# A change to a kernel

A Trainium2 kernel in raw Bass. Each change is traced through the code before it is run; then its result is given, and at the end why.

## The inputs

From the reference program:

~~~python
D_MODEL = 1024
BATCH = 1
SEQ = 256
DEPTH = 2
ATT_HEADS = 8
ATT_HEAD_DIM = 64
ATT_V_DIM = 2 * ATT_HEAD_DIM
ROPE_DIM = ATT_HEAD_DIM // 4
ROPE_THETA = 500000.0
Q_BLOCK = 128
SSM_INNER = 2 * D_MODEL
SSM_HEAD_DIM = 64
SSM_HEADS = SSM_INNER // SSM_HEAD_DIM
SSM_GROUPS = 8
SSM_STATE = 128
SSM_CONV = 5
SSM_CHUNK = 128
DT_MIN = 0.001
DT_MAX = 0.1
PEER_HEADS = 8
PEER_KEYS = 128
PEER_EXPERTS = PEER_KEYS * PEER_KEYS
PEER_KEY_DIM = 256
PEER_HALF = PEER_KEY_DIM // 2
PEER_TOPK = 16
PEER_BLOCK = 128
RMS_EPS = 1e-6
Q_COLS = ATT_HEADS * 2 * ATT_HEAD_DIM
K_COLS = ATT_HEADS * 2 * ATT_HEAD_DIM
V_COLS = ATT_HEADS * ATT_V_DIM
Z_COLS = SSM_INNER
XBC_COLS = SSM_INNER + 2 * SSM_GROUPS * SSM_STATE
DT_COLS = 2 * SSM_HEADS
GATE_COLS = 2 * D_MODEL
IN_COLS = Q_COLS + K_COLS + V_COLS + Z_COLS + XBC_COLS + DT_COLS + GATE_COLS
kernel_name = "hybrid_diffattn_ssd_peer_encoder"
~~~

The reference program's inputs, by name, type and shape:

~~~text
x: float32 [1, 256, 1024]
positions: int32 [1, 256]
norm1_g: float32 [2, 1024]
w_in: float32 [2, 1024, 11328]
gate_b: float32 [2, 2048]
diff_lam: float32 [2, 4, 64]
subln_g: float32 [2, 128]
w_att_br: float32 [2, 1024, 1024]
conv_w: float32 [2, 5, 4096]
conv_b: float32 [2, 4096]
dt_bias: float32 [2, 2, 32]
a_log: float32 [2, 2, 32]
d_skip: float32 [2, 32]
ssm_norm_g: float32 [2, 2048]
w_ssm_br: float32 [2, 2048, 1024]
w_out: float32 [2, 1024, 1024]
norm2_g: float32 [2, 1024]
peer_wq: float32 [2, 1024, 2048]
peer_keys: float32 [2, 8, 2, 128, 128]
peer_u: float32 [2, 16384, 1024]
peer_v: float32 [2, 16384, 1024]
final_g: float32 [1024]
~~~

## The kernel

This version passes the check below. Parts that the changes do not touch are left out, as marked.

~~~python
import math
from contextlib import ExitStack
import numpy as np
import concourse.bass as bass
from concourse import mybir
F32 = mybir.dt.float32
U32 = mybir.dt.uint32
I32 = mybir.dt.int32
ALU = mybir.AluOpType
ACT = mybir.ActivationFunctionType
AX = mybir.AxisListType
DEPTH, SEQ, DM = 2, 256, 1024
P = 128
TB = SEQ // P
KD = DM // P
HEADS, HD, VD = 8, 64, 128
ROPE = HD // 4
THETA = 500000.0
INNER, SH, SP_, GROUPS, STATE, CONV = 2048, 32, 64, 8, 128, 5
HPG = SH // GROUPS
XT = INNER // P
NXBC = (INNER + 2 * GROUPS * STATE) // P
PH, PK, TOPK = 8, 128, 16
EXPERTS = PK * PK
SLOTS = PH * TOPK
EPS = 1e-6
# ... lines 27 to 43 stand in the diff
    _at += _s
NPAR = _at
CONST_SIZES = [("ident", P), ("tri_le", P), ("tri_ge", P), ("ones", P), ("prot", P), ("iota", TOPK), ("freq", 1)]
CONST = {}
# ... lines 48 to 50 left out
    _at += _s
NCONST = _at
PAIR = 2
# ... lines 54 to 60 stand in the diff
    def __init__(self, sem, per_layer):
        self.sem, self.per_layer = sem, per_layer
    def at(self, layer, n):
        return layer * self.per_layer + n
class Steps:
    def __init__(self, eng, count, layer):
        self.eng, self.count, self.layer, self.n = eng, count, layer, 0
    def do(self, ins):
        self.n += 1
        ins.then_inc(self.count.sem, 1)
    def wait(self):
        self.eng.wait_ge(self.count.sem, self.count.at(self.layer, self.n))
def bc(ap, axis, n):
    shape = list(ap.shape)
    shape.insert(axis, n)
    return ap.unsqueeze(axis).broadcast_to(shape)
def encoder_kernel(nc, x, positions, consts, params, w_stream, w_dt, keys_t, norm2_rows, final_row,
                   peer_uv, out):
    with ExitStack() as ctx:
# ... lines 80 to 82 left out
        def place(at, name, shape, dt=F32):
            size = int(np.prod(shape[1:])) * 4
            assert at + size <= end, (name, at + size, end)
            return nc.alloc_sbuf_tensor_at(name, shape, dt, offset=at), (at + size + 31) // 32 * 32
# ... lines 87 to 110 left out
        def const(name):
            return cst[:, CONST[name][0]:CONST[name][1]]
# ... lines 113 to 119 left out
        at = arena
        xbc, at = place(at, "xbc", [P, NXBC, SEQ])
        qk, at = place(at, "qk", [P, 2 * HEADS, SEQ])
        x_fwd, _ = place(at - 2 * HEADS * SEQ * 4, "x_fwd", [P, TB, INNER])
        attT, _ = place(at, "attT", [P, KD, SEQ])
        x_bwd, _ = place(at, "x_bwd", [P, TB, INNER])
        v_tok, at = place(at + KD * SEQ * 4, "v_tok", [P, TB, DM])
        zT, at = place(at, "zT", [P, XT, SEQ])
        gateT, at = place(at, "gateT", [P, 2 * KD, SEQ])
        temps = at
        m_mat, at = place(at, "m_mat", [P, 2, 6, HPG, P])
        cbm, at = place(at, "cbm", [P, 2, 6, P])
        fbuf, at = place(at, "fbuf", [P, 3, HPG, TB, P])
        dt_v, at = place(at, "dt_v", [P, TB, 2 * SH])
        a_v, at = place(at, "a_v", [P, TB, 2 * SH])
        f_col, at = place(at, "f_col", [P, TB, 2 * SH])
        off_b, at = place(at, "off_b", [P, 2 * SH])
        sp, at2 = place(temps + 16384, "sp", [P, 6, TB * 2 * SH])
        c_tmp, at2 = place(at2, "c_tmp", [P, 2, 2, SEQ])
        xn, _ = place(temps, "xn", [P, TB, DM])
# ... lines 140 to 144 left out
        y_sq2, _ = place(temps, "y_sq2", [P, 2, 2, SEQ])
        r_bc, _ = place(temps + 8192, "r_bc", [P, SEQ])
        trig, _ = place(temps, "trig", [P, 4, SEQ])
        pos_i, _ = place(temps + 8192, "pos_i", [P, SEQ], I32)
        o_view = fbuf[:, 0:2].rearrange("p n r b l -> p (n r b l)").rearrange("p (b h e) -> p b h e", b=TB, h=HEADS)
        cs_rows, _ = place(temps + 20480, "cs_rows", [P, TB, P])
        at = arena
        ring, at = place(at, "ring", [P, RING, 2 * DM])
        out1, _ = place(arena + 6 * 2 * DM * 4, "out1", [P, 4096])
# ... lines 154 to 160 stand in the diff
        eq, _ = place(at, "eq", [P, 2, TOPK, TOPK])
        cand, at = place(at, "cand", [P, 2, TOPK, TOPK])
        vals, at = place(at, "vals", [P, 4, TOPK])
        idxs, at = place(at, "idxs", [P, 4, TOPK], U32)
        best, at = place(at, "best", [P, 2, TOPK])
        posn, at = place(at, "posn", [P, 2, TOPK], U32)
        idxf, at = place(at, "idxf", [P, 4, TOPK])
        ab_u, at = place(at, "ab_u", [P, 2, 2 * TOPK], U32)
        ab_f, at = place(at, "ab_f", [P, 2, 2 * TOPK])
        selv, at = place(at, "selv", [P, 2, 2 * TOPK])
        ex_i, at = place(at, "ex_i", [P, TB, SLOTS], U32)
        gsum, at = place(at, "gsum", [P, TB, PH])
        gate_w, at = place(at, "gate_w", [P, TB, PH, TOPK])
        act_u, at = place(at, "act_u", [P, TB, SLOTS])
        gel, at = place(at, "gel", [P, TB, SLOTS])
        wgt, at = place(at, "wgt", [P, TB, SLOTS])
        diag, at = place(at, "diag", [P, 2 * PAIR, P])
        bank = [ctx.enter_context(nc.psum_tensor(f"bank{i}", [P, 512], F32)) for i in range(8)]
        def two(b):
            return bank[b][:].rearrange("p (j t) -> p j t", j=2)
        def once(name):
            return ctx.enter_context(nc.semaphore(name))
        def sem(name, per_layer):
            return Count(once(name), per_layer)
# ... lines 185 to 199 left out
        bank_full = sem("bank_full", FILLS)
        bank_empty = sem("bank_empty", FILLS)
# ... lines 202 to 241 left out
        ysq_ready = sem("ysq_ready", XT // 2)
        ysq_used = sem("ysq_used", XT // 2)
        yms_ready = sem("yms_ready", 1)
# ... lines 245 to 254 stand in the diff
        wgt_ready = sem("wgt_ready", LAYER_PAIRS)
        diag_ready = sem("diag_ready", LAYER_PAIRS)
        pair_used = sem("pair_used", LAYER_PAIRS)
        acc_begun = sem("acc_begun", TB)
        dve_step = sem("dve_step", DVE_STEPS)
# ... lines 260 to 269 left out
        def _(sync):
# ... lines 271 to 273 left out
            sync.dma_start(pos_i[:], positions.broadcast_to([P, SEQ])).then_inc(setup_loaded, 16)
# ... lines 275 to 293 left out
        def _(pe):
            def wait(sig, n, L):
                pe.wait_ge(sig.sem, sig.at(L, n))
            pe.wait_ge(setup_loaded, 80)
            for L in range(DEPTH):
# ... lines 299 to 323 left out
                def half(c, u, m):
                    if u == 0:
                        chunk_wait(c)
                    wait(bank_empty, m - 1, L)
# ... lines 328 to 336 left out
                wait(bank_empty, 4, L)
# ... lines 338 to 340 left out
                for c in range(2):
                    for i in range(4 * c, 4 * c + 4):
                        wait(bank_empty, M_QK + i + 1, L)
# ... lines 344 to 349 left out
                    for b in range(TB):
                        m = M_V + 2 * c + b
                        wait(bank_empty, m - 1, L)
# ... lines 353 to 410 left out
                wait(bank_empty, M_GATT + 4, L)
# ... lines 412 to 423 left out
                wait(bank_empty, M_ATT + 4, L)
# ... lines 425 to 479 left out
                for i in range(XT // 2):
                    wait(ysq_ready, i + 1, L)
                    for u in range(2):
                        ins = pe.matmul(bank[4][:, 0:SEQ], ones, y_sq2[:, i % 2, u, :],
# ... lines 484 to 486 left out
                wait(bank_empty, M_GSSM + 4, L)
# ... lines 488 to 490 left out
                def out_product(b, c, ks):
                    w = (w_ring[:, ring_slot(C_OUT), :] if c == 0 else out1[:]).rearrange("p (k n) -> p k n", k=KD)
                    for k in ks:
                        ins = pe.matmul(bank[4 + 2 * b + c][:], gateT[:, k, b * P:(b + 1) * P], w[:, k, :],
                                        start=(k == 0), stop=(k == KD - 1))
                        if k == 0 and b == c:
                            ins.then_inc(chunk_freed.sem, 1)
                    if ks[-1] == KD - 1:
                        ins.then_inc(mix_full.sem, 1)
                def route_bank(f):
                    if f >= M_NORM2 + 4:
                        wait(bank_empty, f - 3, L)
                    return bank[f % 4]
                def turn_block(b):
                    wait(xn_ready, 2 + b, L)
                    for j in range(2):
                        to = route_bank(FILL["t", j, b])
                        for k in range(4):
                            ins = pe.transpose(to[:, k * P:(k + 1) * P], h2[:, b, (4 * j + k) * P:(4 * j + k + 1) * P],
                                               ident)
# ... lines 511 to 534 stand in the diff
                chunk_wait(C_OUT)
                out_product(0, 0, range(KD))
                pe.wait_ge(out1_loaded.sem, out1_loaded.at(L, 16))
                out_product(0, 1, range(KD))
                out_product(1, 0, range(5))
                turn_block(0)
# ... lines 541 to 558 stand in the diff
                key_scores(0, 1)
                pe.wait_ge(wq3_loaded.sem, wq3_loaded.at(L, 16))
                for b in range(TB):
                    b0 = 4 + 2 * b
                    pe.wait_ge(mix_empty.sem, mix_empty.at(L, 10 + 2 * b))
                    for n in range(2):
                        ins = pe.matmul(bank[b0 + n][:], ident, x_tok[:, b, n * 512:(n + 1) * 512], start=True,
                                        stop=False, skip_group_check=True)
                    ins.then_inc(acc_begun.sem, 1)
                    for k in range(BLOCK_PAIRS):
                        m = BLOCK_PAIRS * b + k
                        pe.wait_ge(diag_ready.sem, diag_ready.at(L, m + 1))
                        for s in range(PAIR):
                            slot = PAIR * (m % RING_PAIRS) + s
                            for n in range(2):
                                ins = pe.matmul(bank[b0 + n][:], diag[:, PAIR * (m % 2) + s, :],
# ... lines 575 to 586 stand in the diff
                act.wait_ge(sig.sem, sig.at(L, n))
            def squares(u, L, b0, b1):
                for b in range(b0, b1):
# ... lines 590 to 593 left out
            def gained(m0, gain, L):
                param = param_of(L)
                for j in range(4):
                    wait(bank_full, m0 + j + 1, L)
                    for k in (2 * j, 2 * j + 1):
                        ins = act.activation(hT[:, k, :], two(j)[:, k % 2, :], ACT.Copy, scale=param(gain, k, 1))
                    ins.then_inc(bank_empty.sem, 1)
# ... lines 601 to 605 left out
            for L in range(DEPTH):
                param = param_of(L)
                act.wait_ge(x_ready.sem, x_ready.at(L, 1))
                squares(0, L, 0, TB)
                act.activation(aneg[:], param("alog"), ACT.Exp).then_inc(alog_exp.sem, 1)
                gained(0, "n1g", L)
                for i in range(8):
                    wait(bank_full, M_QK + i + 1, L)
                    act.activation(qk[:, 2 * i:2 * i + 2, :], two(i % 2), ACT.Copy).then_inc(bank_empty.sem, 1)
                for i in range(4):
                    c, b = divmod(i, 2)
                    wait(bank_full, M_V + i + 1, L)
                    act.activation(v_tok[:, b, c * 512:(c + 1) * 512], bank[i % 2][:], ACT.Copy).then_inc(bank_empty.sem, 1)
# ... lines 619 to 635 left out
                def raw(j):
                    wait(bank_full, M_XBC + j + 1, L)
                    act.activation(xbc[:, 2 * j:2 * j + 2, :], two(j % 2), ACT.Copy).then_inc(bank_empty.sem, 1)
# ... lines 639 to 643 left out
                for h in range(HEADS):
# ... lines 645 to 653 left out
                    act.activation(wT[:, p], two(4 + p), ACT.Copy).then_inc(wT_ready.sem, 1)
# ... lines 655 to 657 left out
                def gate(m, tile):
# ... lines 659 to 662 left out
                    ins.then_inc(bank_empty.sem, 1)
# ... lines 664 to 668 left out
                for j in range(4):
                    wait(bank_full, M_ATT + j + 1, L)
                    act.activation(attT[:, 2 * j:2 * j + 2, :], two(4 + j), ACT.Copy, scale=subg[:, 0:1])\
                        .then_inc(bank_empty.sem, 1)
                def aside(m):
# ... lines 674 to 678 left out
                    act.activation(zT[:, 2 * i:2 * i + 2, :], two(i % 2), ACT.Silu).then_inc(bank_empty.sem, 1)
# ... lines 680 to 683 left out
                def cross_exps(g, t):
                    d, b, col = (0, 1, HPG * g) if t == 4 else (1, 0, SH + HPG * g)
# ... lines 686 to 708 left out
                for g in range(GROUPS):
# ... lines 710 to 712 left out
                    if g < 5:
                        aside(M_Z + 2 + 2 * g)
# ... lines 715 to 718 left out
                    if g < 5:
                        aside(M_Z + 3 + 2 * g)
# ... lines 721 to 726 left out
                act.dma_start(keys[:], keys_t[L].rearrange("p (t k) -> p t k", k=PK))\
                    .then_inc(peer_loaded.sem, 16)
                act.dma_start(g2row[:], norm2_rows[L:L + 1].broadcast_to([P, DM])).then_inc(peer_loaded.sem, 16)
                wait(yms_ready, 1, L)
                act.activation(r_bc[:], r_bc[:], ACT.Sqrt).then_inc(yrms_ready.sem, 1)
                def turned(b):
                    for j in range(2):
                        f = FILL["t", j, b]
                        wait(bank_full, f + 1, L)
# ... lines 736 to 762 stand in the diff
                        act.wait_ge(gate_ready.sem, gate_ready.at(L, p + 1))
                    act.wait_ge(gelu_done.sem, gelu_done.at(L, m + 1))
                    gates = gate_w[:, b].rearrange("p h k -> p (h k)")
                    for s in range(PAIR):
                        ins = act.activation(wgt[:, b, j + s:j + s + 1], gel[:, b, j + s:j + s + 1], ACT.Copy,
# ... lines 768 to 772 left out
                    for s in range(PAIR):
                        ins = act.activation(diag[:, PAIR * (m % 2) + s, :], ident, ACT.Copy,
                                             scale=wgt[:, b, j + s:j + s + 1])
                    ins.then_inc(diag_ready.sem, 1)
                act.wait_ge(mix_empty.sem, mix_empty.at(L, 10))
                squares(1, L, 0, 1)
# ... lines 779 to 806 stand in the diff
        @block.vector
        def _(dve):
            def wait(sig, n, L):
                dve.wait_ge(sig.sem, sig.at(L, n))
# ... lines 811 to 821 left out
            trig_do(dve.tensor_scalar(trig[:, 0, :], trig[:, 0, :], const("freq"), None, ALU.mult))
            for side, quarter in ((2, 0.0), (3, 0.25)):
                trig_do(dve.tensor_scalar(trig[:, 1, :], trig[:, 0, :], 1.0 / (2 * math.pi), quarter, ALU.mult, ALU.add))
                trig_do(dve.tensor_scalar(trig[:, 1, :], trig[:, 1, :], MAGIC, None, ALU.add))
                trig_do(dve.tensor_scalar(trig[:, 1, :], trig[:, 1, :], -MAGIC, None, ALU.add))
                for n, t in enumerate((T1, T2, T3)):
                    trig_do(dve.scalar_tensor_tensor(out=trig[:, side, :], in0=trig[:, 1, :], scalar=-t,
                                                     in1=trig[:, 0 if n == 0 else side, :], op0=ALU.mult, op1=ALU.add))
                if quarter:
                    trig_do(dve.tensor_scalar(trig[:, side, :], trig[:, side, :], math.pi / 2, None, ALU.add))
# ... lines 832 to 834 left out
            for L in range(DEPTH):
                param = param_of(L)
                st = Steps(dve, dve_step, L)
                def step(ins):
                    st.do(ins)
                    st.wait()
# ... lines 841 to 849 left out
                dve.tensor_reduce(lam2[:], lamp[:], AX.X, ALU.add).then_inc(lam_in.sem, 1)
# ... lines 851 to 859 left out
                for i in range(HEADS):
# ... lines 861 to 866 left out
                    dve.tensor_tensor(pair, pair, rot_tmp[:], ALU.add).then_inc(rot_empty.sem, 1)
                wait(dt_proj, 1, L)
                dve.tensor_tensor(sp[:, 0, :].rearrange("p (b n) -> p b n", b=TB),
                                  bank[3][:, 0:2 * 2 * SH].rearrange("p (b n) -> p b n", b=TB),
                                  bc(param("dtb"), 1, TB), ALU.add).then_inc(dt_abs_in.sem, 1)
# ... lines 872 to 885 left out
                dve.tensor_tensor(a_v[:], dt_v[:], bc(aneg[:], 1, TB), ALU.mult).then_inc(a_ready.sem, 1)
# ... lines 887 to 896 left out
                def convolve(j):
                    wait(bank_empty, M_XBC + j + 1, L)
# ... lines 899 to 945 left out
                dve.tensor_scalar(ossq[:], ossq[:], 1.0 / VD, EPS, ALU.mult, ALU.add).then_inc(oms_ready.sem, 1)
                wait(orms_ready, 1, L)
                step(dve.reciprocal(ossq[:], ossq[:]))
                dve.tensor_tensor(o16, o16, bc(ossq[:], 2, VD), ALU.mult).then_inc(att_normed.sem, 1)
# ... lines 950 to 957 left out
                wait(bank_empty, M_ATT, L)
# ... lines 959 to 971 left out
                def differences(g, ts):
# ... lines 973 to 975 left out
                    for t in ts:
# ... lines 977 to 979 left out
                        for r in range(HPG):
                            col = d * SH + HPG * g + r
# ... lines 982 to 998 left out
                def skip_and_gate(g):
# ... lines 1000 to 1005 left out
                    wait(bank_empty, M_Z + g + 1, L)
# ... lines 1007 to 1021 left out
                for t in range(XT):
                    wait(ysq_ready, t // 2 + 1, L)
                    ins = dve.tensor_scalar(zT[:, t, :], zT[:, t, :], param("sng", t, 1), None, ALU.mult)
                ins.then_inc(m_scaled.sem, 1)
                wait(ysq_used, XT // 2, L)
                dve.tensor_scalar(r_bc[:], bank[4][:, 0:SEQ], 1.0 / INNER, EPS, ALU.mult, ALU.add)\
                    .then_inc(yms_ready.sem, 1)
                wait(yrms_ready, 1, L)
                wait(bank_empty, M_NORM2, L)
                step(dve.reciprocal(r_bc[:], r_bc[:]))
                step(dve.tensor_tensor(gateT[:, KD:2 * KD, :], gateT[:, KD:2 * KD, :], bc(r_bc[:], 1, KD), ALU.mult))
                for i in range(4):
                    dve.wait_ge(mix_full.sem, mix_full.at(L, 4 + i + 1))
                    step(dve.tensor_tensor(s_tmp[:, 0:2, :], two(i), gateT[:, KD + 2 * i:KD + 2 * i + 2, :], ALU.mult))
                    g = gateT[:, 2 * i:2 * i + 2, :]
                    dve.tensor_tensor(g, g, s_tmp[:, 0:2, :], ALU.add).then_inc(mix_empty.sem, 1)
                    wait(mix_empty, 4 + i + 1, L)
                def add_and_norm(b):
                    for c in range(2):
# ... lines 1041 to 1043 left out
                        dve.tensor_tensor(xs, bank[4 + 2 * b + c][:], xs, ALU.add).then_inc(mix_empty.sem, 1)
                    root(1 + b, b, b + 1)
                    if b == 0:
                        wait(peer_loaded, 32, L)
                    dve.scalar_tensor_tensor(out=h2[:, b, :], in0=x_tok[:, b, :], scalar=rstd[:, b:b + 1], in1=g2row[:],
# ... lines 1049 to 1085 stand in the diff
                    for h in heads:
                        ins = dve.max(best[:, h, 0:8], flat[:, h, :])
                    st.do(ins)
                    yield
                    st.wait()
                    for h in heads:
                        ins = dve.max_index(posn[:, h, 0:8], best[:, h, 0:8], flat[:, h, :])
                    st.do(ins)
                    yield
                    st.wait()
                    for h in heads:
                        ins = dve.match_replace(flat[:, h, :], best[:, h, 0:8], flat[:, h, :], NEG)
                    st.do(ins)
                    yield
                    st.wait()
                    for h in heads:
                        ins = dve.max(best[:, h, 8:16], flat[:, h, :])
                    st.do(ins)
                    yield
                    st.wait()
                    for h in heads:
                        ins = dve.max_index(posn[:, h, 8:16], best[:, h, 8:16], flat[:, h, :])
# ... lines 1108 to 1152 stand in the diff
                    q, turn = m % RING_PAIRS, m // RING_PAIRS + L * len(range(m % RING_PAIRS, LAYER_PAIRS, RING_PAIRS))
                    if m in (0, BLOCK_PAIRS):
                        wait(xn_ready, 2 + b, L)
                    dve.wait_ge(gathered[q], 32 * (turn + 1))
                    for s in range(PAIR):
                        row = ring[:, PAIR * q + s, 0:DM]
                        ins = dve.scalar_tensor_tensor(out=row, in0=row, scalar=1.0, in1=h2[:, b, :],
                                                       op0=ALU.mult, op1=ALU.mult,
                                                       accum_out=act_u[:, b, PAIR * k + s:PAIR * k + s + 1])
                    ins.then_inc(dots_done.sem, 1)
                def take_block(b):
                    dve.wait_ge(pair_used.sem, pair_used.at(L, BLOCK_PAIRS * (b + 1)))
                    for n in range(2):
                        ins = dve.tensor_copy(x_tok[:, b, n * 512:(n + 1) * 512], bank[4 + 2 * b + n][:])
                    ins.then_inc(x_ready.sem, 1)
                for _ in route(0):
# ... lines 1169 to 1183 stand in the diff
                assert st.n == DVE_STEPS, st.n
            dve.wait_ge(sq_done.sem, sq_done.at(DEPTH, 1))
            dve.tensor_scalar(rms[:], ssq[:], 1.0 / DM, EPS, ALU.mult, ALU.add).then_inc(ms_ready.sem, 1)
            dve.wait_ge(rms_ready.sem, rms_ready.at(DEPTH, 1))
            dve.reciprocal(rstd[:], rms[:]).then_inc(fin_step, 1)
# ... lines 1189 to 1195 left out
        def _(pool):
            def wait(sig, n, L):
                pool.wait_ge(sig.sem, sig.at(L, n))
            pool.wait_ge(setup_loaded, 80)
            for L in range(DEPTH):
# ... lines 1201 to 1203 left out
                wait(bank_full, M_ATT + 4, L)
                for n in range(F_UNITS):
                    g, d = divmod(n, 2)
                    if n >= 3:
                        gf, df = divmod(n - 3, 2)
                        pool.wait_ge(diff_ready.sem, diff_ready.at(L, 4 * gf + 2 * df + 2))
                        pool.wait_ge(offexp_done.sem, offexp_done.at(L, 2 * gf + df + 1))
                    row = d * SH + HPG * g
                    slot, _ = unit(L, g, d)
# ... lines 1213 to 1223 stand in the diff
                        if m == 4:
                            pool.wait_ge(bank_full.sem, bank_full.at(L, FILL["q", 0, 1] + 1))
# ... lines 1226 to 1236 stand in the diff
def _features(v):
    return v.reshape(DEPTH, -1, P).transpose(0, 2, 1)
def _rows(v):
    return np.broadcast_to(v.reshape(DEPTH, 1, -1), (DEPTH, P, v[0].size))
def _constants():
    c = np.zeros((P, NCONST), np.float32)
    col = {k: slice(*v) for k, v in CONST.items()}
    i = np.arange(P)
    c[:, col["ident"]] = np.eye(P)
    c[:, col["tri_le"]] = i[:, None] <= i[None, :]
    c[:, col["tri_ge"]] = i[:, None] >= i[None, :]
    c[:, col["ones"]] = 1.0
    half = ROPE // 2
    prot = np.zeros((P, P), np.float32)
    freq = np.zeros(P, np.float32)
    for c0 in range(0, P, HD):
        for j in range(half):
            prot[c0 + half + j, c0 + j] = -1.0
            prot[c0 + j, c0 + half + j] = 1.0
            freq[c0 + j] = freq[c0 + half + j] = np.float32(THETA ** (-2.0 * j / ROPE))
    c[:, col["prot"]] = prot
    c[:, col["iota"]] = np.arange(TOPK)
    c[:, col["freq"]] = freq[:, None]
    return c
def kernel(x, positions, norm1_g, w_in, gate_b, diff_lam, subln_g, w_att_br, conv_w, conv_b, dt_bias, a_log, d_skip,
# ... lines 1262 to 1278 left out
    row0 = np.array([[l * EXPERTS] for l in range(DEPTH)], np.float32)
# ... lines 1280 to 1296 left out
    ins, maps = [], {}
# ... lines 1298 to 1305 left out
~~~

## The check

Each version is built for the chip and then run in the instruction-level simulator with its race detector on. The run must end, and the outputs must be finite and agree with the reference within bounds. A version can fail by a data race, a semaphore race, a deadlock, NaN or inf, wrong values, a read of memory that it has not written, or a refusal by the build. The simulator fills memory that was never written with NaN and refuses most reads of bytes that still belong to an earlier tile.

## Change 1, to the kernel above

~~~diff
--- before.py
+++ after.py
@@ -27,17 +27,21 @@
 NEG = -3.0e38
 C_QK, C_V, C_XBC, C_GATT, C_ATT, C_Z, C_GSSM, C_SSM, C_OUT, C_WQ, CHUNKS = 0, 4, 6, 14, 16, 18, 22, 24, 28, 30, 34
 RINGED = 31
-M_QK, M_V, M_XBC, M_GATT, M_ATT, M_Z, M_GSSM, M_NORM2, FILLS = 4, 12, 16, 32, 36, 40, 48, 52, 72
-ROUTE_FILLS = [("t", 0, 0), ("t", 1, 0), ("q", 0, 0), ("s", 0, 0), ("q", 1, 0), ("q", 2, 0), ("s", 1, 0), ("s", 2, 0),
-               ("t", 0, 1), ("t", 1, 1), ("q", 0, 1), ("s", 0, 1), ("q", 3, 0), ("s", 3, 0), ("q", 1, 1), ("s", 1, 1),
-               ("q", 2, 1), ("s", 2, 1), ("q", 3, 1), ("s", 3, 1)]
-LATE = [(3, 0, 3), (1, 1, 18), (2, 1, 34), (3, 1, 50)]
+M_QK, M_V, M_XBC, M_GATT, M_ATT, M_Z, M_GSSM, M_NORM2, FILLS = 4, 12, 16, 32, 36, 40, 48, 52, 74
+ROUTE_FILLS = [("t", 0, 0), ("t", 1, 0), ("q", 0, 0), ("s", 0, 0), ("q", 2, 0), ("s", 2, 0), ("q", 4, 0), ("q", 8, 0),
+               ("s", 4, 0), ("s", 8, 0), ("t", 0, 1), ("t", 1, 1), ("q", 0, 1), ("s", 0, 1), ("q", 12, 0), ("s", 12, 0),
+               ("q", 4, 1), ("s", 4, 1), ("q", 8, 1), ("s", 8, 1), ("q", 12, 1), ("s", 12, 1)]
+LATE = [(12, 0, 3), (4, 1, 18), (8, 1, 34), (12, 1, 50)]
+PARTS = [(0, 0, 1), (0, 1, 1), (0, 2, 2), (0, 4, 2), (0, 6, 2), (1, 0, 2), (1, 2, 2), (1, 4, 2), (1, 6, 2)]
 PARAM_SIZES = [("n1g", KD), ("n2g", KD), ("sng", XT), ("cw", NXBC * CONV), ("cb", NXBC), ("gb", 2 * KD),
                ("sub", 1), ("dsk", XT), ("dtb", 2 * SH), ("alog", 2 * SH), ("lam", 4 * HD), ("laminit", 1), ("row0", 1)]
 PARAM = {}
 FILL = {f: M_NORM2 + i for i, f in enumerate(ROUTE_FILLS)}
 QUERY_SLOT = {f[1:]: i % 2 for i, f in enumerate(f for f in ROUTE_FILLS if f[0] == "q")}
-PARTS = PH // 2
+def unit_tiles(t0, b):
+    return 2 if b == 0 and t0 < 4 else 4
+def score_slot(t0, b):
+    return 4 if b == 1 and t0 == 0 else t0 // 4
 _at = 0
 for _n, _s in PARAM_SIZES:
     PARAM[_n] = (_at, _at + _s)
@@ -54,7 +58,6 @@
 RING_PAIRS = 5
 RING = PAIR * RING_PAIRS
 BLOCK_PAIRS = SLOTS // PAIR
-PART_PAIRS = BLOCK_PAIRS // (PH // 2)
 LAYER_PAIRS = TB * BLOCK_PAIRS
 LOG_TERMS = [1.0 / (2 * k + 1) for k in range(8, 0, -1)]
 class Count:
@@ -154,7 +157,7 @@
         wq0, _ = place(arena + 8 * 2 * DM * 4, "wq0", [P, 4096])
         wq3, at = place(at, "wq3", [P, 4096])
         h2, at = place(at, "h2", [P, TB, DM])
-        sc, at = place(at, "sc", [P, PARTS, 4, PK])
+        sc, at = place(at, "sc", [P, 5, 4, PK])
         qryT, at = place(at, "qryT", [P, 2, 4, P])
         keys, at = place(at, "keys", [P, 2 * PH, PK])
         g2row, at = place(at, "g2row", [P, DM])
@@ -245,10 +248,10 @@
         yrms_ready = sem("yrms_ready", 1)
         m_scaled = sem("m_scaled", 1)
         peer_loaded = sem("peer_loaded", 32)
-        best_shift = sem("best_shift", TB * PARTS)
-        best_exp = sem("best_exp", TB * PARTS)
-        gate_ready = sem("gate_ready", TB * PARTS)
-        experts_ready = sem("experts_ready", TB * PARTS)
+        best_shift = sem("best_shift", len(PARTS))
+        best_exp = sem("best_exp", len(PARTS))
+        gate_ready = sem("gate_ready", len(PARTS))
+        experts_ready = sem("experts_ready", len(PARTS))
         gathered = [once(f"gathered{q}") for q in range(RING_PAIRS)]
         dots_done = sem("dots_done", LAYER_PAIRS)
         gelu_done = sem("gelu_done", LAYER_PAIRS)
@@ -511,24 +514,25 @@
                         ins.then_inc(bank_full.sem, 1)
                 def wq(c):
                     return wq0[:] if c == 0 else wq3[:] if c == 3 else w_ring[:, ring_slot(C_OUT + c), :]
-                def query_tiles(c, b, js):
-                    f = FILL["q", c, b]
+                def query_tiles(t0, b, js):
+                    f = FILL["q", t0, b]
                     to = route_bank(f) if js[0] == 0 else bank[f % 4]
-                    w = wq(c).rearrange("p (k n) -> p k n", k=KD)
+                    w = wq(t0 // 4).rearrange("p (k n) -> p k n", k=KD)
                     for j in js:
+                        col = (t0 % 4 + j) * P
                         for k in range(KD):
-                            ins = pe.matmul(to[:, j * P:(j + 1) * P], w[:, k, j * P:(j + 1) * P],
+                            ins = pe.matmul(to[:, j * P:(j + 1) * P], w[:, k, col:col + P],
                                             hT[:, k, b * P:(b + 1) * P], start=(k == 0), stop=(k == KD - 1))
-                    if js[-1] == 3:
+                    if js[-1] == unit_tiles(t0, b) - 1:
                         ins.then_inc(bank_full.sem, 1)
-                def key_scores(c, b):
-                    f = FILL["s", c, b]
+                def key_scores(t0, b):
+                    f = FILL["s", t0, b]
                     to = route_bank(f)
-                    wait(bank_empty, FILL["q", c, b] + 1, L)
-                    for j in range(4):
-                        ins = pe.matmul(to[:, j * PK:(j + 1) * PK], qryT[:, QUERY_SLOT[c, b], j, :], keys[:, 4 * c + j, :],
+                    wait(bank_empty, FILL["q", t0, b] + 1, L)
+                    for j in range(unit_tiles(t0, b)):
+                        ins = pe.matmul(to[:, j * PK:(j + 1) * PK], qryT[:, QUERY_SLOT[t0, b], j, :], keys[:, t0 + j, :],
                                         start=True, stop=True)
-                        if j == 0 and b == 1 and c in (1, 2):
+                        if j == 0 and b == 1 and t0 in (4, 8):
                             ins.then_inc(chunk_freed.sem, 1)
                     ins.then_inc(bank_full.sem, 1)
                 pe.wait_ge(mix_empty.sem, mix_empty.at(L, 8))
@@ -541,18 +545,20 @@
                 out_product(1, 0, range(5, 6))
                 pe.wait_ge(wq0_loaded.sem, wq0_loaded.at(L, 16))
                 wait(bank_empty, FILL["t", 1, 0] + 1, L)
-                query_tiles(0, 0, range(4))
+                query_tiles(0, 0, range(2))
                 out_product(1, 0, range(6, 7))
                 pe.wait_ge(peer_loaded.sem, peer_loaded.at(L, 32))
                 key_scores(0, 0)
+                query_tiles(2, 0, range(2))
                 out_product(1, 0, range(7, 8))
+                key_scores(2, 0)
                 out_product(1, 1, range(KD))
                 chunk_wait(C_OUT + 1)
-                query_tiles(1, 0, range(4))
+                query_tiles(4, 0, range(4))
                 chunk_wait(C_OUT + 2)
-                query_tiles(2, 0, range(4))
-                key_scores(1, 0)
-                key_scores(2, 0)
+                query_tiles(8, 0, range(4))
+                key_scores(4, 0)
+                key_scores(8, 0)
                 turn_block(1)
                 wait(bank_empty, FILL["t", 1, 1] + 1, L)
                 query_tiles(0, 1, range(4))
@@ -575,12 +581,12 @@
                                                 ring[:, slot, DM + n * 512:DM + (n + 1) * 512],
                                                 start=False, stop=True, skip_group_check=True)
                         ins.then_inc(pair_used.sem, 1)
-                        for qc, qb, first in LATE:
+                        for t0, qb, first in LATE:
                             if m in range(first, first + 8, 2):
                                 j = (m - first) // 2
-                                query_tiles(qc, qb, range(j, j + 1))
+                                query_tiles(t0, qb, range(j, j + 1))
                             if m == first + 9:
-                                key_scores(qc, qb)
+                                key_scores(t0, qb)
         @block.scalar
         def _(act):
             def wait(sig, n, L):
@@ -736,27 +742,29 @@
                         act.activation(hT[:, 4 * j:4 * j + 4, b * P:(b + 1) * P],
                                        bank[f % 4][:].rearrange("p (k t) -> p k t", k=4), ACT.Copy)\
                             .then_inc(bank_empty.sem, 1)
-                def query_out(c, b):
-                    f = FILL["q", c, b]
+                def query_out(t0, b):
+                    f, n = FILL["q", t0, b], unit_tiles(t0, b)
                     wait(bank_full, f + 1, L)
-                    act.activation(qryT[:, QUERY_SLOT[c, b]], bank[f % 4][:].rearrange("p (j t) -> p j t", j=4), ACT.Copy)\
+                    act.activation(qryT[:, QUERY_SLOT[t0, b], 0:n, :],
+                                   bank[f % 4][:, 0:n * P].rearrange("p (j t) -> p j t", j=n), ACT.Copy)\
                         .then_inc(bank_empty.sem, 1)
-                def scores_out(c, b):
-                    f = FILL["s", c, b]
+                def scores_out(t0, b):
+                    f, n, j = FILL["s", t0, b], unit_tiles(t0, b), t0 % 4
                     wait(bank_full, f + 1, L)
-                    if b == 1:
-                        act.wait_ge(experts_ready.sem, experts_ready.at(L, c + 1))
-                    act.activation(sc[:, c], bank[f % 4][:].rearrange("p (t k) -> p t k", k=PK), ACT.Copy)\
+                    if b == 1 and t0 >= 4:
+                        act.wait_ge(experts_ready.sem, experts_ready.at(L, t0 // 4 + 2))
+                    act.activation(sc[:, score_slot(t0, b), j:j + n, :],
+                                   bank[f % 4][:, 0:n * PK].rearrange("p (t k) -> p t k", k=PK), ACT.Copy)\
                         .then_inc(bank_empty.sem, 1)
                 def gate_exp(p):
-                    b, c = divmod(p, PARTS)
-                    g = gate_w[:, b, 2 * c:2 * c + 2, :]
+                    b, h0, nh = PARTS[p]
+                    g = gate_w[:, b, h0:h0 + nh, :]
                     act.wait_ge(best_shift.sem, best_shift.at(L, p + 1))
                     act.activation(g, g, ACT.Exp).then_inc(best_exp.sem, 1)
                 def weigh(p, i):
-                    b, c = divmod(p, PARTS)
-                    m = PART_PAIRS * p + i
-                    j = PAIR * (PART_PAIRS * c + i)
+                    b, h0, nh = PARTS[p]
+                    j = TOPK * h0 + PAIR * i
+                    m = BLOCK_PAIRS * b + j // PAIR
                     act.wait_ge(dots_done.sem, dots_done.at(L, m + 1))
                     act.activation(gel[:, b, j:j + PAIR], act_u[:, b, j:j + PAIR], ACT.Gelu).then_inc(gelu_done.sem, 1)
                     if i == 0:
@@ -779,28 +787,31 @@
                 turned(0)
                 query_out(0, 0)
                 scores_out(0, 0)
-                query_out(1, 0)
+                query_out(2, 0)
+                scores_out(2, 0)
+                query_out(4, 0)
                 gate_exp(0)
                 act.wait_ge(mix_empty.sem, mix_empty.at(L, 12))
                 squares(2, L, 1, 2)
-                query_out(2, 0)
-                scores_out(1, 0)
-                scores_out(2, 0)
+                query_out(8, 0)
+                scores_out(4, 0)
+                scores_out(8, 0)
                 turned(1)
-                for p in range(TB * PARTS):
-                    for i in range(PART_PAIRS):
-                        m = PART_PAIRS * p + i
+                for p, (b, h0, nh) in enumerate(PARTS):
+                    pairs = nh * TOPK // PAIR
+                    for i in range(pairs):
+                        m = BLOCK_PAIRS * b + h0 * TOPK // PAIR + i
                         weigh(p, i)
-                        if i == 11 and p + 1 < TB * PARTS:
+                        if i == pairs - (5 if nh == 2 else 3) and p + 1 < len(PARTS):
                             gate_exp(p + 1)
                         if m == 1:
                             query_out(0, 1)
                             scores_out(0, 1)
-                        for qc, qb, first in LATE:
+                        for t0, qb, first in LATE:
                             if m == first + 8:
-                                query_out(qc, qb)
+                                query_out(t0, qb)
                             if m == first + 11:
-                                scores_out(qc, qb)
+                                scores_out(t0, qb)
             act.wait_ge(x_ready.sem, x_ready.at(DEPTH, 1))
             act.dma_start(g2row[:], final_row.broadcast_to([P, DM])).then_inc(peer_loaded.sem, 16)
             squares(0, DEPTH, 0, TB)
@@ -1049,37 +1060,39 @@
                                              op0=ALU.mult, op1=ALU.mult).then_inc(xn_ready.sem, 1)
                 add_and_norm(0)
                 def route(p):
-                    b, c = divmod(p, PARTS)
-                    top = range(4)
-                    heads = range(2)
-                    wait(bank_empty, FILL["s", c, b] + 1, L)
+                    b, h0, nh = PARTS[p]
+                    n, t0 = nh * TOPK, 2 * h0
+                    c, j0 = score_slot(t0 // 4 * 4, b), t0 % 4
+                    top = range(2 * nh)
+                    heads = range(nh)
+                    wait(bank_empty, FILL["s", t0, b] + 1, L)
                     for t in top:
-                        ins = dve.max(vals[:, t, 0:8], sc[:, c, t, :])
+                        ins = dve.max(vals[:, t, 0:8], sc[:, c, j0 + t, :])
                     st.do(ins)
                     yield
                     st.wait()
                     for t in top:
-                        ins = dve.max_index(idxs[:, t, 0:8], vals[:, t, 0:8], sc[:, c, t, :])
+                        ins = dve.max_index(idxs[:, t, 0:8], vals[:, t, 0:8], sc[:, c, j0 + t, :])
                     st.do(ins)
                     yield
                     st.wait()
                     for t in top:
-                        ins = dve.match_replace(sc[:, c, t, :], vals[:, t, 0:8], sc[:, c, t, :], NEG)
+                        ins = dve.match_replace(sc[:, c, j0 + t, :], vals[:, t, 0:8], sc[:, c, j0 + t, :], NEG)
                     st.do(ins)
                     yield
                     st.wait()
                     for t in top:
-                        ins = dve.max(vals[:, t, 8:16], sc[:, c, t, :])
+                        ins = dve.max(vals[:, t, 8:16], sc[:, c, j0 + t, :])
                     st.do(ins)
                     yield
                     st.wait()
                     for t in top:
-                        ins = dve.max_index(idxs[:, t, 8:16], vals[:, t, 8:16], sc[:, c, t, :])
+                        ins = dve.max_index(idxs[:, t, 8:16], vals[:, t, 8:16], sc[:, c, j0 + t, :])
                     st.do(ins)
                     yield
                     st.wait()
-                    v4 = vals[:].rearrange("p (h c) k -> p h c k", c=2)
-                    st.do(dve.tensor_tensor(cand[:], bc(v4[:, :, 0, :], 3, TOPK), bc(v4[:, :, 1, :], 2, TOPK), ALU.add))
+                    v4 = vals[:, 0:2 * nh].rearrange("p (h c) k -> p h c k", c=2)
+                    st.do(dve.tensor_tensor(cand[:, 0:nh], bc(v4[:, :, 0, :], 3, TOPK), bc(v4[:, :, 1, :], 2, TOPK), ALU.add))
                     yield
                     st.wait()
                     flat = cand[:].rearrange("p h i j -> p h (i j)")
@@ -1108,45 +1121,44 @@
                     st.do(ins)
                     yield
                     st.wait()
-                    slots = slice(2 * c * TOPK, 2 * (c + 1) * TOPK)
-                    pv = posn[:].rearrange("p h k -> p (h k)")
-                    dve.tensor_scalar(ab_u[:, 0, :], pv, 4, None, ALU.logical_shift_right)
-                    dve.tensor_scalar(ab_u[:, 1, :], pv, 15, None, ALU.bitwise_and)
-                    st.do(dve.tensor_copy(idxf[:], idxs[:]))
-                    g = gate_w[:, b, 2 * c:2 * c + 2, :]
-                    dve.tensor_tensor(g, best[:],
-                                      best[:, :, 0:1].broadcast_to([P, 2, TOPK]),
+                    slots = slice(h0 * TOPK, (h0 + nh) * TOPK)
+                    pv = posn[:, 0:nh].rearrange("p h k -> p (h k)")
+                    dve.tensor_scalar(ab_u[:, 0, 0:n], pv, 4, None, ALU.logical_shift_right)
+                    dve.tensor_scalar(ab_u[:, 1, 0:n], pv, 15, None, ALU.bitwise_and)
+                    st.do(dve.tensor_copy(idxf[:, 0:2 * nh], idxs[:, 0:2 * nh]))
+                    g = gate_w[:, b, h0:h0 + nh, :]
+                    dve.tensor_tensor(g, best[:, 0:nh], best[:, 0:nh, 0:1].broadcast_to([P, nh, TOPK]),
                                       ALU.subtract).then_inc(best_shift.sem, 1)
                     yield
                     st.wait()
-                    st.do(dve.tensor_copy(ab_f[:], ab_u[:]))
+                    st.do(dve.tensor_copy(ab_f[:, :, 0:n], ab_u[:, :, 0:n]))
                     yield
                     st.wait()
-                    i4 = idxf[:].rearrange("p (h c) k -> p h c k", c=2)
+                    i4 = idxf[:, 0:2 * nh].rearrange("p (h c) k -> p h c k", c=2)
                     for half in range(2):
-                        st.do(dve.tensor_tensor(eq[:].rearrange("p h k j -> p (h k) j"), bc(ab_f[:, half, :], 2, TOPK),
-                                                bc(const("iota"), 1, 2 * TOPK), ALU.is_equal))
+                        st.do(dve.tensor_tensor(eq[:, 0:nh].rearrange("p h k j -> p (h k) j"), bc(ab_f[:, half, 0:n], 2, TOPK),
+                                                bc(const("iota"), 1, n), ALU.is_equal))
                         yield
                         st.wait()
-                        st.do(dve.tensor_tensor(eq[:], eq[:], bc(i4[:, :, half, :], 2, TOPK), ALU.mult))
+                        st.do(dve.tensor_tensor(eq[:, 0:nh], eq[:, 0:nh], bc(i4[:, :, half, :], 2, TOPK), ALU.mult))
                         yield
                         st.wait()
-                        st.do(dve.tensor_reduce(selv[:, half, :], eq[:].rearrange("p h k j -> p (h k) j"), AX.X, ALU.add))
+                        st.do(dve.tensor_reduce(selv[:, half, 0:n], eq[:, 0:nh].rearrange("p h k j -> p (h k) j"), AX.X, ALU.add))
                         yield
                         st.wait()
-                    st.do(dve.scalar_tensor_tensor(out=selv[:, 0, :], in0=selv[:, 0, :], scalar=float(PK),
-                                                   in1=selv[:, 1, :], op0=ALU.mult, op1=ALU.add))
+                    st.do(dve.scalar_tensor_tensor(out=selv[:, 0, 0:n], in0=selv[:, 0, 0:n], scalar=float(PK),
+                                                   in1=selv[:, 1, 0:n], op0=ALU.mult, op1=ALU.add))
                     yield
                     st.wait()
-                    dve.tensor_scalar(ex_i[:, b, slots], selv[:, 0, :], param("row0"), None, ALU.add)\
+                    dve.tensor_scalar(ex_i[:, b, slots], selv[:, 0, 0:n], param("row0"), None, ALU.add)\
                         .then_inc(experts_ready.sem, 1)
                 def softmax(p):
-                    b, c = divmod(p, PARTS)
-                    g = gate_w[:, b, 2 * c:2 * c + 2, :]
+                    b, h0, nh = PARTS[p]
+                    g = gate_w[:, b, h0:h0 + nh, :]
                     dve.wait_ge(best_exp.sem, best_exp.at(L, p + 1))
-                    step(dve.tensor_reduce(gsum[:, b, 2 * c:2 * c + 2], g, AX.X, ALU.add))
-                    step(dve.reciprocal(gsum[:, b, 2 * c:2 * c + 2], gsum[:, b, 2 * c:2 * c + 2]))
-                    dve.tensor_tensor(g, g, bc(gsum[:, b, 2 * c:2 * c + 2], 2, TOPK), ALU.mult)\
+                    step(dve.tensor_reduce(gsum[:, b, h0:h0 + nh], g, AX.X, ALU.add))
+                    step(dve.reciprocal(gsum[:, b, h0:h0 + nh], gsum[:, b, h0:h0 + nh]))
+                    dve.tensor_tensor(g, g, bc(gsum[:, b, h0:h0 + nh], 2, TOPK), ALU.mult)\
                         .then_inc(gate_ready.sem, 1)
                 def dots(m):
                     b, k = divmod(m, BLOCK_PAIRS)
@@ -1169,15 +1181,17 @@
                     pass
                 add_and_norm(1)
                 softmax(0)
-                for p in range(TB * PARTS):
-                    ahead = route(p + 1) if p + 1 < TB * PARTS else iter(())
-                    for i in range(PART_PAIRS):
-                        dots(PART_PAIRS * p + i)
-                        for _ in range(2):
+                ahead = (n for n in range(1, len(PARTS)) for _ in route(n))
+                for p, (b, h0, nh) in enumerate(PARTS):
+                    pairs = nh * TOPK // PAIR
+                    for i in range(pairs):
+                        m = BLOCK_PAIRS * b + h0 * TOPK // PAIR + i
+                        dots(m)
+                        for _ in range(6 if m < 4 else 3 if m < 12 else 2):
                             next(ahead, None)
-                        if i == 13 and p + 1 < TB * PARTS:
+                        if i == pairs - (3 if nh == 2 else 2) and p + 1 < len(PARTS):
                             softmax(p + 1)
-                        if i == 2 and p == PARTS:
+                        if b == 1 and h0 == 0 and i == 2:
                             take_block(0)
                 take_block(1)
                 dve.wait_ge(x_ready.sem, x_ready.at(L, 1 + TB))
@@ -1213,11 +1227,10 @@
                     pool.dma_start(fbuf[:, slot].rearrange("p r b l -> p (r b l)"),
                                    rows_dram[L:L + 1, row:row + HPG, :].rearrange("o r t -> o (r t)")
                                    .broadcast_to([P, HPG * TB * P])).then_inc(f_loaded[slot], 16)
-                for p in range(TB * PARTS):
-                    b, c = divmod(p, PARTS)
+                for p, (b, h0, nh) in enumerate(PARTS):
                     pool.wait_ge(experts_ready.sem, experts_ready.at(L, p + 1))
-                    for i in range(PART_PAIRS):
-                        m = PART_PAIRS * p + i
+                    for i in range(nh * TOPK // PAIR):
+                        m = BLOCK_PAIRS * b + h0 * TOPK // PAIR + i
                         q = m % RING_PAIRS
                         if m == 3:
                             pool.wait_ge(mix_full.sem, mix_full.at(L, 12))
@@ -1226,11 +1239,11 @@
                         if m >= RING_PAIRS:
                             pool.wait_ge(pair_used.sem, pair_used.at(L, m - RING_PAIRS + 1))
                         for s in range(PAIR):
-                            j = PAIR * (PART_PAIRS * c + i) + s
+                            j = TOPK * h0 + PAIR * i + s
                             pool.indirect_dma_start(ring[:, PAIR * q + s, :], None, peer_uv,
                                                     bass.IndirectOffsetOnAxis(ap=ex_i[:, b, j:j + 1], axis=0))\
                                 .then_inc(gathered[q], 16)
-DVE_STEPS = 258
+DVE_STEPS = 280
 def _columns(w, parts):
     d, k, n = w.shape
     return w.reshape(d, k // P, P, parts, n // parts).transpose(0, 3, 2, 1, 4).reshape(d, parts, P, -1)
~~~

### Trace

1. Hunks in order.
 - Constants: `FILLS` goes 72 to 74, `ROUTE_FILLS` has 22 keys by first tile and block, `LATE` is rekeyed, `PARTS` becomes a list of nine (b, h0, nh), and `unit_tiles` and `score_slot` are new.
 - `PART_PAIRS` is removed.
 - `sc` has five slots instead of four, so every later buffer shifts by 2048 bytes.
 - Four semaphores count `len(PARTS)` per layer.
 - PE: `query_tiles` and `key_scores` are keyed by tile. The first unit is split into (0,0) and (2,0), and the PE order changes.
 - ACT: `query_out`, `scores_out`, `gate_exp` and `weigh` are rekeyed. The pair loop runs over `PARTS`.
 - DVE: `route`, `softmax` and the pair loop change. One chained generator `ahead` is advanced 6, 3 or 2 steps per pair.
 - Pool: the gather loop runs over `PARTS`. `DVE_STEPS` goes 258 to 280.

2. Fill numbers. M_NORM2 is 52. t0 is 52 and 53, q(0,0) 54, s(0,0) 55, q(2,0) 56, s(2,0) 57, q(4,0) 58, q(8,0) 59, s(4,0) 60, s(8,0) 61, block 1 turns 62 and 63, q(0,1) 64, s(0,1) 65, q(12,0) 66, s(12,0) 67, q(4,1) 68, s(4,1) 69, q(8,1) 70, s(8,1) 71, q(12,1) 72, s(12,1) 73. The total 52+22 = 74 equals `FILLS`. PE and ACT both run in this order, so the counted `bank_full` and `bank_empty` thresholds match their fills.

3. Banks. Fill 56 reuses bank 0 after `wait(bank_empty, f - 3, L)` = 53, so fill 52 is out. Fill 59 waits for 56, which frees bank 3 of s(0,0). Fill 65 waits for 62, so s(8,0) has left bank 1. `js[-1] == unit_tiles(t0, b) - 1` fires at tile 1 for the split units and at tile 3 otherwise. For t0=2 the column is `(t0 % 4 + j) * P` = 256 and 384 in `wq0`, which are the right tiles.

4. Query slots alternate 0,1,0,1,0,1,0,1,0. Could `query_out(4,0)` overwrite slot 0 while s(0,0) reads it? ACT runs `scores_out(0, 0)` first, and that waits for `bank_full` of fill 55, so the read has finished. `query_out(8,0)` follows `scores_out(2, 0)` in the same way.

5. Score slots. `scores_out(2,0)` writes `sc[:, 0, 2:4]` while route(0) uses tiles 0 and 1, so the bytes are disjoint. Block 1, t0=0 goes to the fresh slot 4. For t0=4 the wait is `experts_ready` 3, which is parts 0 to 2, and part 2 is the reader of slot 1. t0=8 waits for 4 and t0=12 for 5; both cover the reader of the slot.

6. Space. `ring` takes 81920 and `wq3` brings it to 98304, `h2` to 106496, `sc` to 116736, `qryT` to 120832, `keys` to 129024, `g2row` to 133120, `cand` to 135168, and the small buffers with `diag` to 144192. The first phase ends at 143104 (`off_b`). The arena's peak grows by 1088 bytes. `end` and `arena` are left out, so the total cannot be formed. The shifted `g2row` covers fbuf slot 0 whole, where before it covered the first half of that slot; the waits ahead of its DMA are left out.

7. Step count. `route` pairs every `st.do` with a `yield`. There are five up to the second `max_index`, one for `cand`, five on `flat`, one for `idxf`, one for `ab_f`, six in the half loop and one combining `selv`: 20. With two in `softmax`, a ninth part adds 22, and 258+22 = 280 agrees with `DVE_STEPS`. So a route takes exactly 20 calls of `next`.

8. PE and ACT prologue. `gate_exp(0)` on ACT waits for route(0), which needs only `bank_empty` 56, given by `scores_out(0, 0)`. PE reaches `out_product(1, 1, ...)` once `query_out(2, 0)` has run, and ACT runs that before `gate_exp(0)`. `squares(2, ...)` needs `mix_empty` 12 from `add_and_norm(1)`, which follows route(0) on DVE. No cycle arises here.

9. Gathers. m = 64b + 8*h0 + i covers 0 to 127 without a gap. Pair 4 lies over `wq0` and still waits for `FILL["q", 0, 1] + 1`. Part 1 needs `experts_ready` 2, emitted at call 21, at m=3, ahead of its gathers at m=8.

10. When does each route start on DVE? Calls made after m=3 are 24, after m=11 48, then 48 + 2(m-11). Route n begins at call 20(n-1)+1, and its first act is `wait(bank_empty, FILL["s", t0, b] + 1, L)`.
 - Route 2, call 21, m=3: s(4,0) was copied by ACT before its loop.
 - Route 4, call 61, m=18: s(12,0) is copied at ACT m = 3+11 = 14, which needs dots 14, already issued.
 - Route 6, call 101, m=38: s(4,1) at ACT m=29.
 - Route 7, call 121, m=48: s(8,1) at ACT m=45.
 All of these have the producer behind DVE's position.

11. Route 8, (1,6,2), has t0=12. It begins at call 141, and 48+2*47 = 142, so that is the first call at m=58. The wait asks for `bank_empty` FILL 73+1 = 74, made only by `scores_out(12, 1)` on ACT at `m == first + 11` = 50+11 = 61.

12. Can ACT reach m=61 while DVE stands at that wait? `weigh` opens with `act.wait_ge(dots_done.sem, dots_done.at(L, m + 1))`. DVE has issued `dots(58)`, so `dots_done` reaches 59 for the layer. ACT passes m=58, including its `query_out(12,1)`, then at m=59 asks for 60. `dots(59)` sits behind the blocked wait in DVE's own stream.

13. Might PE release it? `key_scores(12,1)` stands at PE m = 50+9 = 59, behind `diag_ready` 60, which ACT sets in `weigh` for m=59. PE stops as well, and fill 73 is never even computed. The cycle is DVE, waiting for ACT's m=61, against ACT, waiting for DVE's `dots(59)`.

14. Could the call count be off by one or two? Clearing the cycle would need route 8 to begin at m=61 or later, call 147 or beyond. The count of 20 is fixed twice, by the listing and by `DVE_STEPS`, so the shortfall of three pairs stands. The removed code drew route 7 of eight during part 6, from m=96, so it never ran that far ahead.

15. Forecast: the unseen space bound and the larger `g2row` overlay are only possible faults. The circular wait in layer 0 at pair 58 depends on no timing, so the version should stop there with DVE, ACT, PE and then Pool all waiting.

Verdict before the run: it deadlocks (chance of passing: 3 in 100).

### Result

The version deadlocked.

~~~text
DeadlockException: Deadlock detected!
simulate(): machine quiescent with 36 timeline(s) still parked — deadlock:
  core 0 I-10254: parked on SemWait { wait: SyncWait { sync_type: semaphore, id: 117, ant_name: Some("bank_empty"), wait_mode: sem_ge_imm, wait_value: Some(74), wait_reg: None }, receive_overhead_ns: 7 }
  core 0 I-13016: parked on SemWait { wait: SyncWait { sync_type: semaphore, id: 179, ant_name: Some("pair_used"), wait_mode: sem_ge_imm, wait_value: Some(60), wait_reg: None }, receive_overhead_ns: 8 }
  core 0 I-202: parked on SemWait { wait: SyncWait { sync_type: semaphore, id: 103, ant_name: Some("chunk_freed"), wait_mode: sem_ge_imm, wait_value: Some(32), wait_reg: None }, receive_overhead_ns: 0 }
[cut]
~~~

## Trying a fix

Steps 11 to 13 found this. I-10254, at bank_empty 74, is DVE's route 8; I-13016, at pair_used 60, is Pool before gathering pair 64. I-202, at chunk_freed 32, is likely sync, stalled as a consequence. The other parked timelines are cut.

~~~diff
--- before.py
+++ after.py
@@ -32,5 +32,5 @@
                ("s", 4, 0), ("s", 8, 0), ("t", 0, 1), ("t", 1, 1), ("q", 0, 1), ("s", 0, 1), ("q", 12, 0), ("s", 12, 0),
                ("q", 4, 1), ("s", 4, 1), ("q", 8, 1), ("s", 8, 1), ("q", 12, 1), ("s", 12, 1)]
-LATE = [(12, 0, 3), (4, 1, 18), (8, 1, 34), (12, 1, 50)]
+LATE = [(12, 0, 3), (4, 1, 18), (8, 1, 34), (12, 1, 46)]
 PARTS = [(0, 0, 1), (0, 1, 1), (0, 2, 2), (0, 4, 2), (0, 6, 2), (1, 0, 2), (1, 2, 2), (1, 4, 2), (1, 6, 2)]
 PARAM_SIZES = [("n1g", KD), ("n2g", KD), ("sng", XT), ("cw", NXBC * CONV), ("cb", NXBC), ("gb", 2 * KD),
~~~

With 46, PE computes s(12,1) at m=55 and ACT copies it at m=57, before route 8 begins at m=58. Query tiles run at 46 to 52, after s(8,1) leaves at 45, so fill order, banks and query slots hold. experts_ready 5 comes at m=28. Every other route already finds its scores, and step counts and space are unchanged. A race hidden by the deadlock, perhaps under the shifted g2row, is the main remaining risk. Chance of passing: 85 in 100.

The patched version passed the check.

The run confirms that moving `(12, 1, 50)` to `(12, 1, 46)` closes the cycle and that no fault the check can see was hidden behind it; a chip did not run it. The patch cures the fault with no added wait and keeps all of the change. It gives up only the later place of that query and score unit. The reading of `chunk_freed` 32 guessed at left-out lines.

## Why change 1 failed

An in-order wait must not precede, on its own engine, work that its producer needs. The rule comes from the code: each engine runs its loop in order, and `weigh` needs the `dots` of the same pair. The Trainium skill's debugging page names unsatisfiable semaphore waits as a cause of hangs, so a chip would hang too (not run). Before the change, each route was drawn only during the part ahead of it.

The trace in hindsight. The forecast was right. Steps 11 to 13 decided it, and they hold. Step 14's recount holds too: call 147 is the first at m=61. Step 6 rested on left-out lines for `end` and `arena`, and for the waits ahead of the `g2row` DMA. The patched version leaves that placement alone and passed, so those doubts close for the check. Step 13 relies on the partly left-out body of `weigh`.

To carry over. When per-item generators are chained into one that runs ahead at a fixed rate, count its calls and place each item's opening wait in the engine's own loop. Compare that position with the iteration at which the other engine makes the increment, and with what that engine needs from this one first.
